# A change to a kernel

A Trainium2 kernel in raw Bass. Each change is traced through the code before it is run; then its result is given, and at the end why.

## The inputs

From the reference program:

~~~python
D_MODEL = 2048
BATCH = 1
SEQ = 256
DEPTH = 1
DEC_BATCH = 8
DEC_SEQ = 8
PAST_LEN = 256
PAGE_SIZE = 128
GLA_HEADS = 4
GLA_DK = 128
GLA_DV = 256
GLA_KW = GLA_HEADS * GLA_DK
GLA_VW = GLA_HEADS * GLA_DV
GLA_RANK = 16
GLA_TAU = 16.0
GLA_CHUNK = 64
FOX_HEADS = 8
FOX_DH = 128
FOX_W = FOX_HEADS * FOX_DH
FOX_BLOCK = 128
D_FF = ((8 * D_MODEL + 3 * 256 - 1) // (3 * 256)) * 256
EPS = 1e-6
IN_SPLITS = (GLA_KW, GLA_KW, GLA_VW, GLA_VW, GLA_RANK, FOX_W, FOX_W, FOX_W, FOX_HEADS, D_MODEL, D_MODEL)
D_IN = 2 * GLA_KW + 2 * GLA_VW + GLA_RANK + 3 * FOX_W + FOX_HEADS + 2 * D_MODEL
kernel_name = 'gla_fox_parallel_hybrid_step'
_drawn_inputs = setup_inputs
def setup_inputs(seed: int = 0) -> dict:
    key = jax.random.key(seed)
    ks = jax.random.split(key, 24)
    f32 = jnp.float32
    n_pages = PAST_LEN // PAGE_SIZE
    n_pool = (DEC_BATCH * n_pages * 5) // 4
    nrm = lambda k, shape, scale: jax.random.normal(k, shape, f32) * scale
    gain = lambda k, shape: 1.0 + 0.02 * jax.random.normal(k, shape, f32)
    page_table = jax.random.permutation(ks[6], n_pool)[: DEC_BATCH * n_pages].reshape(DEC_BATCH, n_pages).astype(jnp.int32)
    return {
        'x_prompt': nrm(ks[0], (BATCH, SEQ, D_MODEL), 1.0),
        'x_sample': nrm(ks[1], (DEC_BATCH, DEC_SEQ, D_MODEL), 1.0),
        'cache_k': nrm(ks[2], (DEPTH, n_pool, PAGE_SIZE, FOX_HEADS, FOX_DH), 1.0),
        'cache_v': nrm(ks[3], (DEPTH, n_pool, PAGE_SIZE, FOX_HEADS, FOX_DH), 1.0),
        'cache_lf': jax.nn.log_sigmoid(2.0 + jax.random.normal(ks[4], (DEPTH, n_pool, PAGE_SIZE, FOX_HEADS), f32)),
        'state_gla': nrm(ks[5], (DEPTH, DEC_BATCH, GLA_HEADS, GLA_DK, GLA_DV), 0.5),
        'page_table': page_table,
        'g_attn': gain(ks[7], (DEPTH, D_MODEL)),
        'w_in': nrm(ks[8], (DEPTH, D_MODEL, D_IN), D_MODEL ** -0.5),
        'w_gla_a2': nrm(ks[9], (DEPTH, GLA_RANK, GLA_KW), GLA_RANK ** -0.5),
        'b_gla_a': nrm(ks[10], (DEPTH, GLA_KW), 0.1),
        'b_fox_f': 2.0 + nrm(ks[11], (DEPTH, FOX_HEADS), 0.1),
        'g_gla_norm': gain(ks[12], (DEPTH, GLA_VW)),
        'w_pa': nrm(ks[13], (DEPTH, GLA_VW, D_MODEL), GLA_VW ** -0.5),
        'w_pb': nrm(ks[14], (DEPTH, FOX_W, D_MODEL), FOX_W ** -0.5),
        'w_o': nrm(ks[15], (DEPTH, D_MODEL, D_MODEL), D_MODEL ** -0.5),
        'g_ffn': gain(ks[16], (DEPTH, D_MODEL)),
        'w_gate': nrm(ks[17], (DEPTH, D_MODEL, D_FF), D_MODEL ** -0.5),
        'w_up': nrm(ks[18], (DEPTH, D_MODEL, D_FF), D_MODEL ** -0.5),
        'w_down': nrm(ks[19], (DEPTH, D_FF, D_MODEL), D_FF ** -0.5),
        'g_final': gain(ks[20], (D_MODEL,)),
    }
def setup_inputs(seed=0):
    import zlib
    import numpy as np
    out = dict(_drawn_inputs(seed))
    spreads = {}
    factors = {'g_gla_norm': 8.0, 'g_ffn': 4.158, 'g_final': 8.266, 'cache_lf': 3.441}
    for name, (base, spread) in spreads.items():
        noise = np.random.default_rng([zlib.crc32(name.encode()), seed]).standard_normal(out[name].shape)
        drawn = base * np.exp(spread * noise) if base else spread * noise
        out[name] = __import__('jax').numpy.asarray(drawn.astype(out[name].dtype))
    for name, factor in factors.items():
        out[name] = (out[name] * factor).astype(out[name].dtype)
    return out
~~~

## The kernel

This version passes the check below. Parts that the changes do not touch are left out, as marked.

~~~python
from contextlib import ExitStack
import numpy as np
import concourse.bass as bass
from concourse import mybir
F32 = mybir.dt.float32
F32R = mybir.dt.float32r
I32 = mybir.dt.int32
I8 = mybir.dt.int8
ALU = mybir.AluOpType
ACT = mybir.ActivationFunctionType
AX = mybir.AxisListType.X
ds = bass.ds
P = 128
EPS = 1e-6
NEVER = -3.0e38
SLOTS = 4
LEAD = 2
UNIT = 8
D, SEQ, NB, NT = 2048, 256, 8, 8
SAMPLE = NB * NT
T = SEQ + SAMPLE
GH, DK, DV = 4, 128, 256
FH, DH = 8, 128
PAGE, PAGES, POOL = 128, 2, 20
RANK = 16
KT = D // P
VT = DV // P
CH = 64
NC = SEQ // CH
CHUNKS, CT = 4, 11
# ... lines 31 to 44 left out
TURNS, JOBS = GH, 20
# ... lines 46 to 52 left out
J_PROJECT = 1
J_MERGE = J_PROJECT + TURNS * JOBS
J_OUT = J_MERGE + 2 * KT
J_FFN = J_OUT + KT
J_CHUNK = 2 * CT + KT
# ... lines 58 to 71 stand in the diff
fox_qk_done fox_v_turned fox_logits_done fox_max_ready fox_tok_copies fox_exp_ready fox_probs_ready
fox_max_s_ready fox_probs_turned fox_probs_t_ready fox_exp_s_ready fox_norm_s_ready fox_probs_s_turned
# ... lines 74 to 85 left out
def hybrid_step(nc, xT, cache_kT, cache_v, cache_lf, state_gla, page_table, gains_in, w_gla_a2, w_narrow, w_project,
                w_merge, w_out, w_gate_up, w_down_a, w_down_b, yT, state_prompt, state_sample, kT, vT, lfT):
    with ExitStack() as ctx:
# ... lines 89 to 93 left out
        a_high = sb("a_high", [P, KT, T], F32R)
        a_low = sb("a_low", [P, KT, T], F32R)
        b_high = sb("b_high", [P, KT, T], F32R)
        b_low = sb("b_low", [P, KT, T], F32R)
        gates = sb("gates", [P, 2 * KT, T])
        fox_qkv = sb("fox_qkv", [P, 2, 3, T])
        rstd_x = sb("rstd_x", [P, T])
        aux = sb("aux", [P, T])
# ... lines 102 to 106 left out
        def part(at, *shape, rows=P, start=0):
            n = 1
            for s in shape:
                n *= s
            v = area[start:start + rows, at:at + n]
            if len(shape) == 2:
                v = v.rearrange("p (a b) -> p a b", a=shape[0])
            return v
# ... lines 115 to 129 stand in the diff
        states_s = part(2048, NB, DV)
        decay = part(4096, T)
# ... lines 132 to 144 left out
        probs_s = part(5248, 2, 5 * SAMPLE)
        o_s = part(5248, 2, DH)
        own_st = part(5504, 2, P, rows=SAMPLE)
# ... lines 148 to 162 stand in the diff
        rtmp = part(960, T)
# ... lines 164 to 169 left out
        ones = sb("ones", [P, P])
        causal = sb("causal", [P, P])
        causal_s = sb("causal_s", [P, 2, SAMPLE])
# ... lines 173 to 178 left out
        gains = sb("gains", [P, 61])
        pages = sb("pages", [1, NB * PAGES], I32)
        c_tok = sb("c_tok", [P, 4, FH])
# ... lines 182 to 184 left out
        def bank(b, a=0, n=512, rows=P):
            return psum[0:rows, b, a:a + n]
        def bank3(b, a, m, n, rows=P):
            return psum[0:rows, b, a:a + m * n].rearrange("p (m n) -> p m n", m=m)
# ... lines 189 to 196 left out
        on = {name: ctx.enter_context(nc.semaphore(name)) for name in SIGNALS}
# ... lines 198 to 200 left out
        def _(sp):
# ... lines 202 to 216 left out
            sp.wait_ge(on["pages_landed"], 16)
            page = []
            for n in range(NB * PAGES):
                page.append(ds(sp.value_load(pages[0:1, n:n + 1], min_val=0, max_val=POOL - 1), 1))
                if n == NB:
                    load(SLOTS, w_project[SLOTS - U_PROJECT])
            for i in range(TURNS):
                for s in range(TURN_UNITS):
# ... lines 225 to 230 stand in the diff
                                         ).then_inc(on["lf_past_landed"], 16)
                    if s == 5:
                        sp.wait_ge(on["fox_pv_done"], 2 * i)
                        sp.dma_start(states_s, state_gla[:, i, :, :].rearrange("b k v -> k b v")
                                     ).then_inc(on["states_landed"], 16)
                    for j, at in enumerate((22, 30)):
                        if at <= s < at + 2:
                            if s == at and j == 0:
                                sp.wait_ge(on["gla_inter_done"], i + 1)
                                sp.wait_ge(on["gla_squares"], 4 * (i + 1))
# ... lines 241 to 277 left out
            for g in range(0, 4, 2):
                sp.wait_ge(on[f"y_ready_{g}"], 1)
                sp.dma_start(yT[:, 4 * g:4 * g + 4, :], gates[:, 8 * g + 4:8 * g + 8, :]).then_inc(on["y_stored"], 16)
            sp.wait_ge(on["y_stored"], 64)
        @block.gpsimd
        def _(pool):
            steps = [0]
            def link(instruction):
                steps[0] += 1
                instruction.then_inc(on["pool_steps"], 1)
                pool.wait_ge(on["pool_steps"], steps[0])
            pool.memset(ones[:, :], 1.0).then_inc(on["ones_ready"], 1)
# ... lines 290 to 301 stand in the diff
            link(pool.affine_select(out=keep_p[0:CH, :], in_=keep_p[0:CH, :], compare_op=ALU.is_ge,
                                    fill=0.0, base=0, pattern=[[1, CH]], channel_multiplier=-1))
            for rows, at in ((P, CH + 32), (CH, 0)):
                keep = keep_s[0:rows, :]
                link(pool.memset(keep, 1.0))
                link(pool.affine_select(out=keep, in_=keep, compare_op=ALU.is_ge, fill=0.0, base=-at,
                                        pattern=[[-NT, 4], [0, NT]], channel_multiplier=1))
                link(pool.affine_select(out=keep, in_=keep, compare_op=ALU.is_ge, fill=0.0, base=at,
                                        pattern=[[1, 32]], channel_multiplier=-1))
            link(pool.memset(own_four[:, :, :], 1.0))
# ... lines 312 to 323 stand in the diff
                link(pool.affine_select(out=causal_t, in_=causal_t, compare_op=ALU.is_ge,
# ... lines 325 to 341 stand in the diff
                    pool.wait_ge(on["fox_qk_done"], head)
                for at in (0, SAMPLE):
                    rows = slice(at, at + SAMPLE)
                    of_batches = ident[rows, rows].rearrange("p (a j h) -> p a j h", a=2, h=FH)[:, :, :, head:head + 1]
                    link(pool.tensor_copy(batch_rows[rows, :, :].rearrange("p a (j x) -> p a j x", j=4),
                                          of_batches.to_broadcast([SAMPLE, 2, 4, 32])))
                pool.sem_inc(on["batch_rows_ready"], 1)
            pool.wait_ge(on["lf_stored"], 16)
# ... lines 350 to 354 left out
        def _(act):
            steps = [0]
            def link(instruction):
                steps[0] += 1
                instruction.then_inc(on["scalar_steps"], 1)
                act.wait_ge(on["scalar_steps"], steps[0])
# ... lines 361 to 368 left out
            def softplus(e, z, name):
# ... lines 370 to 398 stand in the diff
                if s in (11, 12):
# ... lines 400 to 462 left out
            def merged_high(m):
                act.wait_ge(on["merged_ready"], m + 1)
                act.activation(a_high[:, m, :], gates[:, tile_a(m), :], ACT.Copy).then_inc(on["merged_high_ready"], 1)
            def scaled_high(m):
# ... lines 467 to 469 left out
                act.activation(square, gates[:, tile_a(m), :], ACT.Square).then_inc(on["square_ready"], 1)
            def y_feature(m):
                act.wait_ge(on["resid_final"], m + 1)
                act.activation(square, gates[:, tile_a(m), :], ACT.Square).then_inc(on["y_square_ready"], 1)
                act.activation(gates[:, tile_b(m), :], gates[:, tile_a(m), :], ACT.Copy,
# ... lines 475 to 481 stand in the diff
                act.wait_ge(on[f"x_landed_{c}"], 16)
# ... lines 483 to 494 stand in the diff
                    if i == 0:
# ... lines 496 to 540 left out
        def _(dve):
            steps = [0]
            def link(instruction):
                steps[0] += 1
                instruction.then_inc(on["vector_steps"], 1)
                dve.wait_ge(on["vector_steps"], steps[0])
            def prepare(u):
# ... lines 548 to 551 left out
                dve.tensor_tensor(low[:, u % SLOTS, 0:n], raw[:, u % SLOTS, 0:n], high[:, u % SLOTS, 0:n].bitcast(F32),
                                  ALU.subtract).then_inc(on["low_ready"], 1)
# ... lines 554 to 558 left out
            def log_sigmoid(z, e):
# ... lines 560 to 566 stand in the diff
                    last = dve.scalar_tensor_tensor(out=q_dec, in0=out, scalar=DK ** -0.5, in1=q_dec if i else rstd_x[:, :],
                                                    op0=ALU.mult, op1=ALU.mult)
                elif k == K:
                    dve.tensor_tensor(k_inv, out, k_inv, ALU.mult)
                    last = dve.tensor_tensor(k_end_f, out, k_end_f, ALU.mult)
                elif k in (R0, R1):
                    link(dve.tensor_tensor(silu_r[:, k - R0, :], out, rstd_x[:, :], ALU.mult))
                    dve.sem_inc(on["r_ready"], 1)
                    dve.sem_inc(on["jobs_read"], 1)
                    return
                elif k < GATES:
                    j, n = (k - FOX) // 3, (k - FOX) % 3
                    if i:
                        dve.wait_ge(on[f"kv_stored_{j}"], 32 * i)
                    if n == 0:
                        last = dve.scalar_tensor_tensor(out=fox_qkv[:, j, n, :], in0=out, scalar=DH ** -0.5, in1=rstd_x[:, :],
                                                        op0=ALU.mult, op1=ALU.mult)
                    else:
                        last = dve.tensor_tensor(fox_qkv[:, j, n, :], out, rstd_x[:, :], ALU.mult)
                else:
# ... lines 587 to 593 stand in the diff
                    dve.wait_ge(on["x_rstd_rough"], 1)
                    refine(rstd_x[:, :], mean_x, tmp_x)
# ... lines 596 to 611 stand in the diff
                    dve.wait_ge(on["constants_ready"], 1)
# ... lines 613 to 643 stand in the diff
                if s in (28, 29, 37):
                    h = 1 + (28, 29, 37).index(s)
                    link(dve.tensor_tensor_scan(decay_all[:, h, :], scan_gla, z_all[:, h, :], 0.0, ALU.mult, ALU.add))
            def sample_state(b):
                end = SEQ + b * NT + NT - 1
                return dve.scalar_tensor_tensor(out=states_s[:, b, :], in0=states_s[:, b, :], scalar=decay[:, end:end + 1],
                                                in1=bank(2 + 2 * (b % 4 // 2) + b // 4, (b % 2) * DV, DV), op0=ALU.mult, op1=ALU.add)
            def silu(i, j):
# ... lines 652 to 655 left out
                link(dve.scalar_tensor_tensor(out=silu_r[:, j, :], in0=silu_r[:, j, :],
# ... lines 657 to 663 stand in the diff
                    for a, n, t in ((0, NC, CH), (SEQ, NB, NT)):
                        bv = b[:, a:a + n * t].rearrange("p (c t) -> p c t", t=t)
                        link(dve.tensor_tensor(k_end_f[:, a:a + n * t].rearrange("p (c t) -> p c t", t=t),
                                               bv[:, :, t - 1:t].to_broadcast([P, n, t]), bv, ALU.subtract))
                    dve.sem_inc(on["to_end_ready"], 1)
# ... lines 669 to 719 left out
                if s == 20:
                    dve.wait_ge(on["gla_turned_back"], i + 1)
                    dve.tensor_tensor(silu_r[:, :, 0:SEQ], silu_r[:, :, 0:SEQ], psum[:, 6:8, SEQ:2 * SEQ], ALU.mult)
                    for a in range(2):
                        for j in range(VT):
                            of_half = silu_r[:, j, SEQ + 32 * a:SEQ + 32 * a + 32].rearrange("p (b t) -> p b t", t=NT)
                            last = dve.tensor_tensor(of_half, of_half, bank(6 + j, P * a, 160).rearrange("p (b y) -> p b y", y=40)[:, :, 0:NT],
# ... lines 727 to 733 left out
            def fox(i, j, step):
                head = 2 * i + j
                if step == 0:
                    dve.wait_ge(on["gla_low_ready"], i + 1)
                    dve.wait_ge(on["fox_qk_done"], head + 1)
                    for a in range(2):
                        c = c_tok[:, 2 + a, head:head + 1]
                        dve.tensor_scalar(probs_s[:, a, 0:2 * P], bank(4 + a, 0, 2 * P), c, None, ALU.add)
                        last = dve.scalar_tensor_tensor(out=probs_s[:, a, 2 * P:], in0=bank(4 + a, 2 * P, SAMPLE), scalar=c,
# ... lines 743 to 782 left out
                dve.tensor_tensor(a, bank((J_MERGE + m) % 2, 0, T), a, ALU.mult).then_inc(on["jobs_read"], 1)
# ... lines 784 to 788 left out
                dve.sem_inc(on["jobs_read"], 1)
# ... lines 790 to 800 left out
                dve.sem_inc(on["jobs_read"], 1)
# ... lines 802 to 813 left out
            def down_read(c, m, final):
# ... lines 815 to 817 left out
                dve.sem_inc(on["jobs_read"], 1)
                if final:
                    dve.sem_inc(on["resid_final"], 1)
# ... lines 821 to 826 left out
            for c in range(8):
                for k in (2 * c, 2 * c + 1):
                    dve.wait_ge(on["x_high_ready"], k + 1)
# ... lines 830 to 854 stand in the diff
                        fox(i, j, s - at)
# ... lines 856 to 897 left out
                        dve.sem_inc(on["jobs_read"], 1)
# ... lines 899 to 903 left out
                        dve.sem_inc(on["jobs_read"], 1)
# ... lines 905 to 927 left out
        def _(pe):
            def multiply(u, k0, x_high, x_low, b, first, last, ready=None, between=None):
                pe.wait_ge(on["low_ready"], u + 1)
                tiles = tiles_of(u)
                for n in range(tiles):
                    k = k0 + n
                    if ready:
                        ready(k)
                    w_high = high[:, u % SLOTS, n * P:(n + 1) * P]
                    w_low = low[:, u % SLOTS, n * P:(n + 1) * P]
                    pe.matmul(bank(b, 0, T), w_high, x_high[:, k, :], start=first and n == 0, stop=False, skip_group_check=True)
                    pe.matmul(bank(b, 0, T), w_high, x_low[:, k, :], start=False, stop=False, skip_group_check=True)
                    done = pe.matmul(bank(b, 0, T), w_low, x_high[:, k, :], start=False, stop=last and n == tiles - 1,
                                     skip_group_check=True)
                    if n == tiles - 1:
                        done.then_inc(on["units_multiplied"], 1)
                    if between:
                        between(n)
            def turn(out, in_, rows, at=0):
                return pe.transpose(out, in_, ident[at:at + rows, at:at + rows])
# ... lines 948 to 986 stand in the diff
                    pe.wait_ge(on["jobs_read"], J_PROJECT + JOBS * i + K + 1)
# ... lines 988 to 1028 left out
                if s == 15 and n == 2:
# ... lines 1030 to 1035 left out
                    for m in range(2):
                        for r in range(4):
                            rows = slice(32 * r, 32 * r + 32)
# ... lines 1039 to 1049 left out
            def fox(i, j, step, n):
# ... lines 1051 to 1064 left out
                if step == -1 and n == 1:
                    pe.wait_ge(on["keys_landed"], 16 * NB * PAGES * (head + 1))
                    for a in range(2):
# ... lines 1068 to 1071 left out
                        for r in range(4):
                            last = add(psum[32 * r:32 * r + 32, 4 + a, 2 * P:2 * P + SAMPLE], q[:, SEQ + 32 * a:SEQ + 32 * a + 32],
                                       k[:, SEQ:T], stop=r == 3)
                    last.then_inc(on["fox_qk_done"], 1)
# ... lines 1076 to 1081 stand in the diff
                            pe.wait_ge(on["fox_probs_st_ready"], 2 * head)
                    if n < 3:
                        rows = P if n < 2 else SAMPLE
# ... lines 1085 to 1121 left out
                if step == 4 and n == 1:
                    pe.wait_ge(on["values_landed"], 16 * NB * PAGES * (head + 1))
                    for a in range(2):
                        for g in range(PAGES):
                            for r in range(4):
                                last = add(psum[32 * r:32 * r + 32, 4 + a, 0:DH], probs_st[:, PAGES * a + g, 32 * r:32 * r + 32],
                                           values[:, PAGES * (4 * a + r) + g, :], stop=g == 1 and r == 3)
                    last.then_inc(on["fox_spv_done"], 1)
                if step == 5:
# ... lines 1131 to 1136 stand in the diff
                    if n == 1:
                        add(bank(3, P, P), v_tok[:, 0, :], probs_t[:, 1, :], start=True)
# ... lines 1139 to 1152 left out
            for c in range(KT // 2):
                for u, b in ((2 * (c // 4), 6), (2 * (c // 4) + 1, J_PROJECT % 2)):
                    pe.wait_ge(on["low_ready"], u + 1)
                    for k in (2 * c, 2 * c + 1):
                        pe.wait_ge(on["x_low_ready"], k + 1)
# ... lines 1158 to 1163 left out
                        if n == UNIT - 1:
                            done.then_inc(on["units_multiplied"], 1)
            for i in range(TURNS):
# ... lines 1167 to 1175 stand in the diff
                    pe.wait_ge(on["fox_out_read"], FH)
            pe.wait_ge(on["gla_low_ready"], TURNS)
            for m in range(2 * KT):
                job = J_MERGE + m
                pe.wait_ge(on["jobs_read"], job - 1)
# ... lines 1181 to 1186 left out
            for s in range(2 * KT):
                job = J_OUT + s // 2
# ... lines 1189 to 1198 left out
            for c in range(CHUNKS):
                for s in range(4 * CT):
                    job = J_FFN + J_CHUNK * c + s // 2
# ... lines 1202 to 1207 left out
                for m in range(KT):
                    job = J_FFN + J_CHUNK * c + 2 * CT + m
# ... lines 1210 to 1223 left out
def _lay_out(inputs):
# ... lines 1225 to 1243 left out
    gains = np.zeros((P, 61), np.float32)
# ... lines 1245 to 1266 left out
def kernel(**inputs):
# ... lines 1268 to 1280 left out
    def prompt(t, *shape):
# ... lines 1282 to 1287 left out
~~~

## The check

Each version is built for the chip and then run in the instruction-level simulator with its race detector on. The run must end, and the outputs must be finite and agree with the reference within bounds. A version can fail by a data race, a semaphore race, a deadlock, NaN or inf, wrong values, a read of memory that it has not written, or a refusal by the build. The simulator fills memory that was never written with NaN and refuses most reads of bytes that still belong to an earlier tile.

## Change 1, to the kernel above

~~~diff
--- before.py
+++ after.py
@@ -58,14 +58,18 @@
 V0, V1, Q, K, R0, R1, FOX, GATES = 0, 1, 2, 3, 4, 5, 6, 12
 G_ATTN, G_FFN, G_FINAL, G_GLA, B_GLA, B_FOX = 0, KT, 2 * KT, 3 * KT, 3 * KT + GH * VT, 3 * KT + GH * VT + GH
 FOX_AT = (21, 31)
+FIRST_BANK = {J_PROJECT + Q: 3, J_PROJECT + K: 4}
+FIRST_READ = {J_PROJECT + Q: 0, J_PROJECT + K: 0, J_PROJECT + R0: 2, J_PROJECT + R1: 3}
+def bank_of(job):
+    return FIRST_BANK.get(job, job % 2)
 SIGNALS = """
 weights_landed_0 weights_landed_1 weights_landed_2 weights_landed_3 pages_landed gains_landed a2_landed lf_past_landed
 x_landed_0 x_landed_1 x_landed_2 x_landed_3 x_landed_4 x_landed_5 x_landed_6 x_landed_7
 x_back_0 x_back_1 x_back_2 x_back_3 states_landed keys_landed values_landed
 state_prompt_stored state_sample_stored kv_stored_0 kv_stored_1 lf_stored y_stored
 high_ready low_ready units_multiplied jobs_read vector_steps scalar_steps pool_steps
-ones_ready ident_ready constants_ready scan_ready x_high_ready x_low_ready x_squared x_summed x_sum_spread x_mean_ready x_rstd_rough
-z_row_ready e_row_ready lf_rows_ready ga1_ready a2_multiplied z_all_ready e_all_ready c_rows_ready c_turned bias_done causal_turned head_rows_ready bias_ready batch_rows_ready
+ones_ready ident_ready constants_ready scan_ready x_high_ready x_low_ready x_squared x_summed x_summed_pool x_sum_spread x_mean_ready x_rstd_rough
+z_row_ready e_row_ready lf_rows_ready ga1_ready a2_multiplied a2_read causal_read z_all_ready e_all_ready c_rows_ready bias_done head_rows_ready bias_ready batch_rows_ready
 to_end_ready decay_ready gla_turned gla_v_ready gla_attn_ready gla_states_done gla_intra_done gla_sample_done
 gla_states_ready gla_states_s_ready gla_o_done gla_inter_done r_ready swish_exp_ready gla_squares
 gla_mean_ready gla_rstd_rough gla_o_scaled gla_turned_back gla_out_ready gla_high_ready gla_low_ready gla_k_own_ready attn_zeroed own_rows_ready
@@ -115,15 +119,15 @@
         x_raw = gates[:, 0:KT, :]
         decay_all = gates[:, 24:28, :]
         gla_v = gates[:, 28:32, :].rearrange("p a b -> p (a b)")[:, 0:3 * DV].rearrange("p (c v) -> p c v", c=3)
-        squares_x = gates[:, 16:20, :].rearrange("p (c a) b -> p c (a b)", c=2)
-        sum_x = gates[:, 20:22, :].rearrange("p a b -> p (a b)")
+        squares_x = gates[:, 16:32, :].rearrange("p (c a) b -> p c (a b)", c=8)
         mean_x, tmp_x = gates[:, 16, :], gates[:, 17, :]
         z_all, e_all = gates[:, 16:20, :], gates[:, 20:24, :]
         scan_gla = gates[:, 8, :]
-        z_row, e_row, lf_rows = (gates[0:FH, 28 + n, :] for n in range(3))
+        z_row, e_row, lf_rows = (gates[0:FH, 25 + n, :] for n in range(3))
+        c_rows = gates[64:64 + FH, 27, :]
+        spare = gates[:, 9:16, :].rearrange("p a b -> p (a b)")
         attn_p = aux[:, 0:2 * CH].rearrange("p (c t) -> p c t", c=2)
         attn_s = aux[:, 2 * CH:2 * CH + P]
-        c_rows = aux[64:64 + FH, :]
         k_tok = part(0, 2, DK)
         k_own = part(256, 2, DK)
         states = part(1024, NC, DV)
@@ -148,15 +152,15 @@
         probs_st = part(5888, 2 * PAGES, P)
         bias_s = b_high[:, KT - 1, :]
         bias_p = b_low[:, KT - 1, 0:SEQ]
-        scan_fox = part(320, T, rows=FH)
-        ga1 = part(640, T, rows=RANK, start=32)
-        w_a2 = part(960, GH * DK, rows=RANK, start=32)
-        lf_past = part(1472, PAGES, NB * FH)
-        later = part(1600, P)
-        causal_t = part(1728, SAMPLE, rows=SAMPLE)
-        causal_four = part(0, 2, P, rows=SAMPLE)
-        minus_head = part(256, NB * FH)
-        c_four = part(1792, 2, P, rows=FH, start=64)
+        scan_fox = spare[0:FH, 0:T]
+        lf_past = spare[:, 320:448].rearrange("p (g n) -> p g n", g=PAGES)
+        later = spare[:, 448:576]
+        causal_t = spare[0:SAMPLE, 576:640]
+        causal_four = spare[0:SAMPLE, 640:896].rearrange("p (a n) -> p a n", a=2)
+        minus_head = spare[:, 896:960]
+        c_four = spare[64:64 + FH, 960:1216].rearrange("p (a n) -> p a n", a=2)
+        w_a2 = spare[32:32 + RANK, 1216:1728]
+        ga1 = spare[32:32 + RANK, 1728:2048]
         square = part(0, T)
         sum_sq = part(320, T)
         rstd = part(640, T)
@@ -225,6 +229,9 @@
                     u = U_PROJECT + TURN_UNITS * i + s
                     if u > SLOTS:
                         load(u, w_project[u - U_PROJECT])
+                    if i == 0 and s == 6:
+                        sp.wait_ge(on["x_sum_spread"], 1)
+                        sp.wait_ge(on["x_low_ready"], KT)
                     if i == 0 and 6 <= s < 10:
                         for n in range(4 * (s - 6), 4 * (s - 6) + 4):
                             sp.dma_start(lf_past[:, n % PAGES, FH * (n // PAGES):FH * (n // PAGES) + FH], cache_lf[page[n], :, :].rearrange("o k h -> (o k) h")
@@ -290,12 +297,7 @@
             link(pool.memset(ident[:, :], 0.0))
             pool.affine_select(out=ident[:, :], in_=ident[:, :], compare_op=ALU.not_equal, fill=1.0, base=0,
                                pattern=[[-1, P]], channel_multiplier=1).then_inc(on["ident_ready"], 1)
-            link(pool.memset(scan_fox, 1.0))
-            link(pool.memset(scan_fox[:, 0:1], 0.0))
-            link(pool.memset(scan_fox[:, SEQ:T].rearrange("p (c t) -> p c t", t=NT)[:, :, 0:1], 0.0))
-            pool.wait_ge(on["ones_ready"], 1)
-            link(pool.affine_select(out=later, in_=ones[:, :], compare_op=ALU.is_gt, fill=0.0, base=0,
-                                    pattern=[[-1, P]], channel_multiplier=1))
+            pool.memset(aux[:, 0:2 * CH + P], 0.0).then_inc(on["attn_zeroed"], 1)
             link(pool.memset(keep_p[:, :], 1.0))
             link(pool.affine_select(out=keep_p[:, :], in_=keep_p[:, :], compare_op=ALU.is_ge,
                                     fill=0.0, base=CH, pattern=[[1, CH]], channel_multiplier=-1))
@@ -312,12 +314,28 @@
             for base, pattern, mult in ((0, [[-NT, 2], [-80, 2], [-32, 2]], 1), (NT - 1, [[NT, 2], [80, 2], [32, 2]], -1)):
                 link(pool.affine_select(out=own_four[:, :, :], in_=own_four[:, :, :], compare_op=ALU.is_ge,
                                         fill=0.0, base=base, pattern=pattern, channel_multiplier=mult))
+            link(pool.memset(causal[:, :], 0.0))
+            link(pool.affine_select(out=causal[:, :], in_=causal[:, :], compare_op=ALU.is_ge, fill=NEVER,
+                                    base=0, pattern=[[-1, P]], channel_multiplier=1))
+            for c in (2, 4, 6):
+                pool.wait_ge(on["x_squared"], c + 1)
+                link(pool.tensor_tensor(squares_x[:, 0, :], squares_x[:, 0, :], squares_x[:, c, :], ALU.add))
+            pool.sem_inc(on["x_summed_pool"], 1)
+            pool.wait_ge(on["x_low_ready"], KT)
+            pool.wait_ge(on["x_squared"], KT // 2)
+            link(pool.memset(scan_gla, 1.0))
+            link(pool.memset(scan_gla[:, 0:SEQ].rearrange("p (c t) -> p c t", t=CH)[:, :, 0:1], 0.0))
+            pool.memset(scan_gla[:, SEQ:T].rearrange("p (c t) -> p c t", t=NT)[:, :, 0:1], 0.0
+                        ).then_inc(on["scan_ready"], 1)
+            link(pool.memset(scan_fox, 1.0))
+            link(pool.memset(scan_fox[:, 0:1], 0.0))
+            link(pool.memset(scan_fox[:, SEQ:T].rearrange("p (c t) -> p c t", t=NT)[:, :, 0:1], 0.0))
+            pool.wait_ge(on["ones_ready"], 1)
+            link(pool.affine_select(out=later, in_=ones[:, :], compare_op=ALU.is_gt, fill=0.0, base=0,
+                                    pattern=[[-1, P]], channel_multiplier=1))
             link(pool.memset(minus_head, 0.0))
             link(pool.affine_select(out=minus_head, in_=minus_head, compare_op=ALU.not_equal,
                                     fill=-1.0, base=-64, pattern=[[0, NB], [-1, FH]], channel_multiplier=1))
-            link(pool.memset(causal[:, :], 0.0))
-            link(pool.affine_select(out=causal[:, :], in_=causal[:, :], compare_op=ALU.is_ge, fill=NEVER,
-                                    base=0, pattern=[[-1, P]], channel_multiplier=1))
             link(pool.memset(causal_t, 0.0))
             for base, pattern, mult in ((0, [[-NT, NB], [0, NT]], 1), (NT - 1, [[NT, NB], [0, NT]], -1),
                                         (0, [[1, SAMPLE]], -1)):
@@ -325,17 +343,8 @@
                                         fill=NEVER, base=base, pattern=pattern, channel_multiplier=mult))
             link(pool.tensor_copy(causal_four.rearrange("p a (r x) -> p a r x", r=4), four_times(causal_t)))
             pool.sem_inc(on["constants_ready"], 1)
-            pool.wait_ge(on["x_low_ready"], KT)
-            pool.wait_ge(on["x_squared"], KT // 2)
-            link(pool.memset(scan_gla, 1.0))
-            link(pool.memset(scan_gla[:, 0:SEQ].rearrange("p (c t) -> p c t", t=CH)[:, :, 0:1], 0.0))
-            pool.memset(scan_gla[:, SEQ:T].rearrange("p (c t) -> p c t", t=NT)[:, :, 0:1], 0.0
-                        ).then_inc(on["scan_ready"], 1)
             pool.wait_ge(on["lf_rows_ready"], 1)
             pool.dma_start(lfT[:, :], lf_rows).then_inc(on["lf_stored"], 16)
-            pool.wait_ge(on["c_turned"], 1)
-            pool.wait_ge(on["bias_done"], 1)
-            pool.memset(aux[:, 0:2 * CH + P], 0.0).then_inc(on["attn_zeroed"], 1)
             pool.wait_ge(on["scan_ready"], 1)
             for head in range(FH):
                 if head:
@@ -370,29 +379,38 @@
                 link(act.activation(e, z, ACT.Abs))
                 link(act.activation(e, e, ACT.Exp, scale=-1.0))
                 act.activation(e, e, ACT.Ln, bias=1.0).then_inc(on[name], 1)
+            def square_x(c):
+                act.activation(squares_x[:, c, :], x_raw[:, 2 * c:2 * c + 2, :].rearrange("p a b -> p (a b)"), ACT.Square
+                               ).then_inc(on["x_squared"], 1)
             def first_turn(s):
-                if s == 2:
+                if s < 2:
+                    for c in ((2, 3, 4), (5, 6, 7))[s]:
+                        square_x(c)
+                if s == 3:
+                    act.wait_ge(on["x_low_ready"], KT)
+                    act.wait_ge(on["x_squared"], KT // 2)
+                    act.dma_start(w_a2, w_gla_a2[:, :]).then_inc(on["a2_landed"], 16)
+                if s == 4:
                     act.wait_ge(on["x_mean_ready"], 1)
                     link(act.activation(rstd_x[:, :], mean_x, ACT.Ln))
                     act.activation(rstd_x[:, :], rstd_x[:, :], ACT.Exp, scale=-0.5).then_inc(on["x_rstd_rough"], 1)
-                if s == 3:
+                if s == 6:
+                    act.wait_ge(on["z_all_ready"], 1)
+                    softplus(e_all[:, 0, :], z_all[:, 0, :], "e_all_ready")
+                if s == 9:
                     act.wait_ge(on["z_row_ready"], 1)
                     softplus(e_row, z_row, "e_row_ready")
-                if s == 4:
-                    act.wait_ge(on["z_all_ready"], 1)
-                    softplus(e_all[:, 0, :], z_all[:, 0, :], "e_all_ready")
-                if s == 8:
+                if s == 26:
                     act.wait_ge(on["z_all_ready"], 2)
                     softplus(e_all[:, 1:4, :], z_all[:, 1:4, :], "e_all_ready")
             def gla(i, s):
-                if s == (5 if i == 0 else 0):
+                if s == (7 if i == 0 else 0):
                     act.wait_ge(on["to_end_ready"], i + 1)
                     act.activation(decay, decay_all[:, i, :], ACT.Exp, scale=1.0 / 16).then_inc(on["decay_ready"], 1)
                     act.activation(k_inv, decay_all[:, i, :], ACT.Exp, scale=-1.0 / 16).then_inc(on["decay_ready"], 1)
                     act.activation(k_end_f, k_end_f, ACT.Exp, scale=1.0 / 16).then_inc(on["decay_ready"], 1)
                 if s == 10:
                     act.wait_ge(on["gla_turned"], i + 1)
-                    act.wait_ge(on["lf_stored"], 16)
                     act.activation(gla_v[:, 0:2, :], bank3(2, 0, 2, DV), ACT.Copy).then_inc(on["gla_v_ready"], 1)
                     act.activation(gla_v[:, 2, :], bank(3, 0, DV), ACT.Copy).then_inc(on["gla_v_ready"], 1)
                     act.activation(k_tok, bank3(5, 0, 2, DK), ACT.Copy).then_inc(on["gla_v_ready"], 1)
@@ -475,7 +493,6 @@
                                scale=gains[:, G_FINAL + m:G_FINAL + m + 1]).then_inc(on["y_feat_ready"], 1)
             act.preload_act_table_set("natural_log_exp_and_others")
             act.dma_start(gains[:, :], gains_in[:, :]).then_inc(on["gains_landed"], 16)
-            act.dma_start(w_a2, w_gla_a2[:, :]).then_inc(on["a2_landed"], 16)
             prepare(0)
             act.wait_ge(on["gains_landed"], 16)
             for c in range(8):
@@ -483,12 +500,10 @@
                 for k in (2 * c, 2 * c + 1):
                     act.activation(a_high[:, k, :], x_raw[:, k, :], ACT.Copy, scale=gains[:, G_ATTN + k:G_ATTN + k + 1]
                                    ).then_inc(on["x_high_ready"], 1)
-                if c >= 2:
-                    act.wait_ge(on["x_summed"], max(1, c - 2))
-                act.activation(squares_x[:, c % 2, :], x_raw[:, 2 * c:2 * c + 2, :].rearrange("p a b -> p (a b)"), ACT.Square
-                               ).then_inc(on["x_squared"], 1)
                 if c in (0, 3, 4):
                     prepare(1 + (0, 3, 4).index(c))
+            square_x(0)
+            square_x(1)
             for i in range(TURNS):
                 for s in range(TURN_UNITS):
                     prepare(U_PROJECT + TURN_UNITS * i + s + LEAD)
@@ -560,7 +575,7 @@
                 return dve.scalar_tensor_tensor(out=z, in0=z, scalar=0.0, in1=e, op0=ALU.min, op1=ALU.subtract)
             def job_read(i, k):
                 dve.wait_ge(on["units_multiplied"], U_PROJECT + TURN_UNITS * i + 2 * k + 2)
-                out = bank((J_PROJECT + JOBS * i + k) % 2, 0, T)
+                out = bank(bank_of(J_PROJECT + JOBS * i + k), 0, T)
                 if k in (V0, V1):
                     last = dve.tensor_tensor(v_f[:, k - V0, :], out, rstd_x[:, :], ALU.mult)
                 elif k == Q:
@@ -587,7 +602,13 @@
                     last = dve.tensor_tensor(gates[:, 8 * i + k - GATES, :], out, rstd_x[:, :], ALU.mult)
                 last.then_inc(on["jobs_read"], 1)
             def first_turn(s):
-                if s == 2:
+                if s < 2:
+                    for c in ((3,), (5, 7))[s]:
+                        dve.wait_ge(on["x_squared"], c + 1)
+                        link(dve.tensor_tensor(squares_x[:, 1, :], squares_x[:, 1, :], squares_x[:, c, :], ALU.add))
+                    if s == 1:
+                        dve.sem_inc(on["x_summed"], 1)
+                if s == 4:
                     dve.wait_ge(on["x_sum_spread"], 1)
                     link(dve.tensor_scalar(mean_x, bank(7, 0, T), 1.0 / D, EPS, ALU.mult, ALU.add))
                     dve.sem_inc(on["x_mean_ready"], 1)
@@ -596,16 +617,21 @@
                     dve.wait_ge(on["units_multiplied"], 3)
                     dve.tensor_tensor(ga1, psum[32:32 + RANK, 6, 0:T], rstd_x[32:32 + RANK, :], ALU.mult
                                       ).then_inc(on["ga1_ready"], 1)
+                    dve.sem_inc(on["jobs_read"], 1)
+                if s == 6:
+                    dve.wait_ge(on["a2_multiplied"], 1)
+                    dve.tensor_scalar(z_all[:, 0, :], bank(2, 0, T), gains[:, B_GLA:B_GLA + 1], None, ALU.add
+                                      ).then_inc(on["z_all_ready"], 1)
+                if s == 7:
+                    dve.wait_ge(on["e_all_ready"], 1)
+                    dve.wait_ge(on["scan_ready"], 1)
+                    link(log_sigmoid(z_all[:, 0, :], e_all[:, 0, :]))
+                    link(dve.tensor_tensor_scan(decay_all[:, 0, :], scan_gla, z_all[:, 0, :], 0.0, ALU.mult, ALU.add))
+                if s == 9:
                     link(dve.tensor_tensor(z_row, bank(6, 0, T, FH), rstd_x[0:FH, :], ALU.mult))
-                    dve.sem_inc(on["jobs_read"], 1)
                     link(dve.tensor_scalar(z_row, z_row, gains[0:FH, B_FOX:B_FOX + 1], None, ALU.add))
                     dve.sem_inc(on["z_row_ready"], 1)
-                if s == 4:
-                    for h in range(GH):
-                        dve.wait_ge(on["a2_multiplied"], h + 1)
-                        last = dve.tensor_scalar(z_all[:, h, :], bank(2 + h, 0, T), gains[:, B_GLA + h:B_GLA + h + 1], None, ALU.add)
-                        if h in (0, 3):
-                            last.then_inc(on["z_all_ready"], 1)
+                if s == 12:
                     dve.wait_ge(on["e_row_ready"], 1)
                     link(dve.scalar_tensor_tensor(out=lf_rows, in0=z_row, scalar=0.0, in1=e_row, op0=ALU.min, op1=ALU.subtract))
                     dve.sem_inc(on["lf_rows_ready"], 1)
@@ -613,31 +639,29 @@
                     link(dve.tensor_tensor_scan(c_rows, scan_fox, lf_rows, 0.0, ALU.mult, ALU.add))
                     dve.tensor_copy(c_four.rearrange("p a (r x) -> p a r x", r=4), four_times(c_rows[:, SEQ:T])
                                     ).then_inc(on["c_rows_ready"], 1)
-                if s == 5:
-                    dve.wait_ge(on["e_all_ready"], 1)
-                    dve.wait_ge(on["scan_ready"], 1)
-                    link(log_sigmoid(z_all[:, 0, :], e_all[:, 0, :]))
-                    link(dve.tensor_tensor_scan(decay_all[:, 0, :], scan_gla, z_all[:, 0, :], 0.0, ALU.mult, ALU.add))
-                if s == 7:
-                    dve.wait_ge(on["c_turned"], 1)
-                    dve.tensor_copy(c_tok[:, :, :], bank3(2, 0, 4, FH))
+                if s == 19:
                     dve.wait_ge(on["ident_ready"], 1)
                     dve.tensor_tensor(head_rows[:, :], ident[:, 0:FH], ident[:, SAMPLE:SAMPLE + FH], ALU.add
                                       ).then_inc(on["head_rows_ready"], 1)
-                    dve.wait_ge(on["causal_turned"], 1)
-                    dve.tensor_copy(causal_s[:, :, :], bank3(5, 0, 2, SAMPLE))
                     dve.wait_ge(on["bias_done"], 1)
-                    own, prompt = bank(6, 0, SAMPLE, SAMPLE), bank(6, SAMPLE, SEQ, SAMPLE)
+                    own, prompt, past = bank(3, 0, SAMPLE, SAMPLE), bank(3, SAMPLE, SEQ, SAMPLE), bank(2, 256, SEQ, SAMPLE)
                     dve.tensor_copy(bias_s[0:SAMPLE, SEQ:T], own)
+                    dve.tensor_copy(bias_s[0:SAMPLE, 0:SEQ], past)
                     link(dve.tensor_copy(bias_p[0:SAMPLE, :], prompt))
                     dve.tensor_tensor(bias_s[SAMPLE:P, SEQ:T], own, bias_s[0:SAMPLE, SEQ:T].bitcast(F32), ALU.subtract)
-                    dve.tensor_tensor(bias_p[SAMPLE:P, :], prompt, bias_p[0:SAMPLE, :].bitcast(F32), ALU.subtract)
-                if s == 9:
-                    dve.wait_ge(on["bias_done"], 2)
-                    past = bank(7, 0, SEQ, SAMPLE)
-                    link(dve.tensor_copy(bias_s[0:SAMPLE, 0:SEQ], past))
-                    dve.tensor_tensor(bias_s[SAMPLE:P, 0:SEQ], past, bias_s[0:SAMPLE, 0:SEQ].bitcast(F32), ALU.subtract
+                    dve.tensor_tensor(bias_s[SAMPLE:P, 0:SEQ], past, bias_s[0:SAMPLE, 0:SEQ].bitcast(F32), ALU.subtract)
+                    dve.tensor_tensor(bias_p[SAMPLE:P, :], prompt, bias_p[0:SAMPLE, :].bitcast(F32), ALU.subtract
                                       ).then_inc(on["bias_ready"], 1)
+                    dve.tensor_copy(c_tok[:, :, :], bank3(2, 0, 4, FH))
+                    dve.tensor_copy(causal_s[:, :, :], bank3(2, 128, 2, SAMPLE)).then_inc(on["causal_read"], 1)
+                if s in (23, 24, 25):
+                    h = s - 22
+                    dve.wait_ge(on["a2_multiplied"], h + 1)
+                    last = dve.tensor_scalar(z_all[:, h, :], bank(3, 0, T), gains[:, B_GLA + h:B_GLA + h + 1], None, ALU.add)
+                    last.then_inc(on["a2_read"], 1)
+                    if h == 3:
+                        dve.wait_ge(on["a2_read"], 3)
+                        dve.sem_inc(on["z_all_ready"], 1)
                 if s == 27:
                     dve.wait_ge(on["e_all_ready"], 2)
                     link(log_sigmoid(z_all[:, 1:4, :], e_all[:, 1:4, :]))
@@ -657,7 +681,7 @@
                                               scalar=gains[:, G_GLA + 2 * i + j:G_GLA + 2 * i + j + 1],
                                               in1=e, op0=ALU.mult, op1=ALU.mult))
             def gla(i, s):
-                if s == (5 if i == 0 else 0):
+                if s == (7 if i == 0 else 0):
                     if i:
                         dve.wait_ge(on["fox_pv_done"], 2 * i)
                     b = decay_all[:, i, :]
@@ -830,25 +854,22 @@
                     dve.scalar_tensor_tensor(out=a_low[:, k, :], in0=x_raw[:, k, :], scalar=gains[:, G_ATTN + k:G_ATTN + k + 1],
                                              in1=a_high[:, k, :].bitcast(F32), op0=ALU.mult, op1=ALU.subtract
                                              ).then_inc(on["x_low_ready"], 1)
-                dve.wait_ge(on["x_squared"], c + 1)
-                if c == 1:
-                    link(dve.tensor_tensor(sum_x, squares_x[:, 0, :], squares_x[:, 1, :], ALU.add))
-                    dve.sem_inc(on["x_summed"], 1)
-                if c > 1:
-                    link(dve.tensor_tensor(sum_x, sum_x, squares_x[:, c % 2, :], ALU.add))
-                    dve.sem_inc(on["x_summed"], 1)
                 if c in (0, 3, 4):
                     prepare(1 + (0, 3, 4).index(c))
             for i in range(TURNS):
                 for s in range(TURN_UNITS):
+                    if i == 0 and s == 8:
+                        job_read(0, K)
                     prepare(U_PROJECT + TURN_UNITS * i + s + LEAD)
                     if s == 0 and i > 0:
                         job_read(i - 1, JOBS - 1)
-                    if i == 0 and s == 2:
+                    if i == 0 and s == 4:
                         first_turn(s)
-                    if s >= 2 and s % 2 == 0:
+                        job_read(0, V0)
+                        job_read(0, V1)
+                    elif s >= 2 and s % 2 == 0 and (i or s not in (2, 8)):
                         job_read(i, s // 2 - 1)
-                    if i == 0 and s > 2:
+                    if i == 0 and s != 4:
                         first_turn(s)
                     gla(i, s)
                     for j, at in enumerate(FOX_AT):
@@ -948,39 +969,42 @@
             def add(out, lhsT, rhs, start=False, stop=False):
                 return pe.matmul(out, lhsT, rhs, start=start, stop=stop, skip_group_check=True)
             def first_turn(s, n):
-                if s == 2 and n == 0:
+                if s == 4 and n == 0:
                     pe.wait_ge(on["ones_ready"], 1)
-                    pe.wait_ge(on["x_summed"], 7)
-                    add(bank(7, 0, T), ones[:, :], sum_x[:, 0:T], start=True)
-                    add(bank(7, 0, T), ones[:, :], sum_x[:, T:2 * T], stop=True).then_inc(on["x_sum_spread"], 1)
-                if s == 4 and n < GH:
-                    h = n
+                    pe.wait_ge(on["x_summed"], 1)
+                    pe.wait_ge(on["x_summed_pool"], 1)
+                    for c in range(2):
+                        for t in range(2):
+                            last = add(bank(7, 0, T), ones[:, :], squares_x[:, c, t * T:(t + 1) * T], start=c + t == 0, stop=c + t == 2)
+                    last.then_inc(on["x_sum_spread"], 1)
+                if (s, n) in ((5, 4), (22, 4), (23, 4), (24, 4)):
+                    h = (5, 22, 23, 24).index(s)
                     if h == 0:
                         pe.wait_ge(on["a2_landed"], 16)
                         pe.wait_ge(on["ga1_ready"], 1)
-                    pe.matmul(bank(2 + h, 0, T), w_a2[:, h * DK:(h + 1) * DK], ga1, start=True, stop=True
+                    elif h == 1:
+                        pe.wait_ge(on["bias_ready"], 1)
+                    else:
+                        pe.wait_ge(on["a2_read"], h - 1)
+                    pe.matmul(bank(3 if h else 2, 0, T), w_a2[:, h * DK:(h + 1) * DK], ga1, start=True, stop=True
                               ).then_inc(on["a2_multiplied"], 1)
-                if s == 6 and n == 0:
+                if s == 18 and n == 4:
                     pe.wait_ge(on["ident_ready"], 1)
                     pe.wait_ge(on["c_rows_ready"], 1)
+                    pe.wait_ge(on["gla_states_s_ready"], 1)
+                    pe.wait_ge(on["lf_past_landed"], 16 * NB * PAGES)
                     for k in range(2):
                         turn(bank(2, FH * k, FH), c_rows[:, k * P:(k + 1) * P], FH, 64)
                     for a in range(2):
-                        last = turn(bank(2, FH * (2 + a), FH), c_four[:, a, :], FH, 64)
-                    last.then_inc(on["c_turned"], 1)
-                if s == 6 and n == 2:
-                    pe.wait_ge(on["constants_ready"], 1)
+                        turn(bank(2, FH * (2 + a), FH), c_four[:, a, :], FH, 64)
                     for a in range(2):
-                        last = turn(bank(5, SAMPLE * a, SAMPLE), causal_four[:, a, :], SAMPLE)
-                    last.then_inc(on["causal_turned"], 1)
+                        turn(bank(2, 128 + SAMPLE * a, SAMPLE), causal_four[:, a, :], SAMPLE)
                     minus = minus_head[64:64 + FH, :]
-                    add(bank(6, 0, SAMPLE, SAMPLE), minus, c_rows[:, SEQ:T], start=True)
-                    add(bank(6, SAMPLE, SEQ, SAMPLE), minus, c_rows[:, 0:SEQ], stop=True).then_inc(on["bias_done"], 1)
-                if s == 8 and n == 2:
-                    pe.wait_ge(on["lf_past_landed"], 16 * NB * PAGES)
-                    add(bank(7, 0, P, SAMPLE), lf_past[:, 0, :], later, start=True)
-                    add(bank(7, 0, P, SAMPLE), lf_past[:, 1, :], ones[:, :])
-                    add(bank(7, P, P, SAMPLE), lf_past[:, 1, :], later, stop=True).then_inc(on["bias_done"], 1)
+                    add(bank(3, 0, SAMPLE, SAMPLE), minus, c_rows[:, SEQ:T], start=True)
+                    add(bank(3, SAMPLE, SEQ, SAMPLE), minus, c_rows[:, 0:SEQ], stop=True)
+                    add(bank(2, 256, P, SAMPLE), lf_past[:, 0, :], later, start=True)
+                    add(bank(2, 256, P, SAMPLE), lf_past[:, 1, :], ones[:, :])
+                    add(bank(2, 256 + P, P, SAMPLE), lf_past[:, 1, :], later, stop=True).then_inc(on["bias_done"], 1)
             def gla(i, s, n):
                 if s == 9 and n == 1:
                     pe.wait_ge(on["ident_ready"], 1)
@@ -1076,6 +1100,8 @@
                 if step == 0:
                     if n == 0:
                         pe.wait_ge(on["jobs_read"], J_PROJECT + JOBS * i + FOX + 3 * j + 3)
+                        if head == 0:
+                            pe.wait_ge(on["causal_read"], 1)
                         if j == 0:
                             pe.wait_ge(on["gla_states_s_ready"], i + 1)
                         else:
@@ -1131,6 +1157,8 @@
                     if n == 0:
                         pe.wait_ge(on["fox_probs_t_ready"], head + 1)
                         pe.wait_ge(on["fox_tok_copies"], 2 * head + 2)
+                        if head == 0:
+                            pe.wait_ge(on["a2_read"], 3)
                         if j == 1:
                             pe.wait_ge(on["fox_out_read"], head)
                         add(bank(3, 0, P), v_tok[:, 0, :], probs_t[:, 0, :], start=True, stop=True)
@@ -1167,9 +1195,9 @@
                 for s in range(2 if i == 0 else 0, TURN_UNITS):
                     u = U_PROJECT + TURN_UNITS * i + s
                     job = J_PROJECT + JOBS * i + s // 2
-                    if s % 2 == 0 and job > J_PROJECT + 1:
-                        pe.wait_ge(on["jobs_read"], job - 1)
-                    multiply(u, (s % 2) * UNIT, a_high, a_low, job % 2, s % 2 == 0, s % 2 == 1,
+                    if s % 2 == 0 and FIRST_READ.get(job, job - 1) and job > J_PROJECT + 1:
+                        pe.wait_ge(on["jobs_read"], FIRST_READ.get(job, job - 1))
+                    multiply(u, (s % 2) * UNIT, a_high, a_low, bank_of(job), s % 2 == 0, s % 2 == 1,
                              between=lambda n: project_between(i, s, n))
             def fox_ready(k):
                 if k == KT - 1:
~~~

### Trace

1. The hunks in order.
- Constants: `bank_of` sends job 3 (Q) to bank 3 and job 4 (K) to bank 4. `FIRST_READ` is {3:0, 4:0, 5:2, 6:3}. Semaphores `x_summed_pool`, `a2_read` and `causal_read` are new. `c_turned` and `causal_turned` are gone.
- Views: `squares_x` has eight slots in gates 16:32. `z_row`, `e_row` and `lf_rows` move from gates 28..30 to 25..27, rows 0:8. `c_rows` moves to gates[64:72, 27].
- The scan, lf_past, causal and a2 constants move to `spare` (gates 9:16).
- SP adds waits before lf_past. Pool reorders constants, adds three sums and zeroes aux early.
- ACT has `square_x`, a later w_a2 DMA and new first-turn steps, and loses a `lf_stored` wait.
- DVE has new sums, moved reads, and steps 6, 7, 9, 12, 19 and 23 to 25.
- PE has a four-matmul sum, split a2 products, and one bias block at s=18. It also gets the `causal_read` and `a2_read` waits and the new job banks.

2. Job banks. The opening loop fills bank 6 (narrow) and bank 1 (V0), units 0 to 3. V1 goes to bank 0, Q to 3, K to 4, R0 to 1, R1 to 0. DVE increments `jobs_read` at s=4: narrow 1, V0 2, V1 3. Q at s=6 gives 4, K at s=8 gives 5, R0 6. Job 5 waits for 2, so V0 is read; job 6 waits for 3, so V1 is read; job 7 waits for 6, so R0 is read. Each reuse is covered.

3. Can the late reads stall the unit ring? At s=4 DVE runs `prepare(8)`, which reuses unit 4's slot; PE multiplies unit 4 at s=2 without a read wait. V1 needs `units_multiplied` 6, which s=3 gives. K before `prepare(12)` needs 10, units 8 and 9; their low halves were prepared at s=4 and 5. PE at (5,4) wants `ga1_ready`, which DVE gives at s=4 before its job reads. No cycle appears.

4. Squares. ACT writes slots 0 and 1 after its loop, 2, 3, 4 at s=0 and 5, 6, 7 at s=1. DVE waits for 4, then 6 and 8, adding slots 3, 5, 7 to slot 1. Pool waits for 3, 5, 7, adding 2, 4, 6 to slot 0. PE waits for both sums; start is c+t==0 and stop c+t==2, four matmuls. DVE writes `mean_x` (gates 16) only after `x_sum_spread`, so all squares have been consumed by then.

5. `spare` over x_raw. It holds 7*320 = 2240 columns; the last view ends at 2048. Pool and ACT wait for `x_low_ready` 16 and `x_squared` 8 before writing. SP waits for `x_sum_spread`, which follows all squares, and `x_low_ready` 16. `a_low` reads x_raw after `a_high` is made, so both readers are done. The next writer is the gate output of turn 1 (gates 8 to 15), after the a2 products at s=24. The h=3 scan at s=37 reads `scan_gla`, also earlier on DVE's own queue and closed by its `link`, whose increment DVE waits for.

6. The a2 product for head 0 uses bank 2 at s=5; z_all[0] is read at s=6. Heads 1 to 3 share bank 3: head 1 waits for `bias_ready`, whose instruction is the last reader of bank 3 in the bias block. Heads 2 and 3 wait for `a2_read` 1 and 2. Fox step 5 waits for `a2_read` 3 before bank 3. `z_all_ready` becomes 2 after `a2_read` 3, so ACT at s=26 has its data.

7. Bias block. `c_rows_ready` is made at DVE s=12 after `constants_ready`, covering causal_four and later. In bank 2 the transposes sit at 0:32 and 128:256, and the past bias at 256:512. The `start=True` clears bits but not data, so the transposes survive; the last product finds clear bits and overwrites. DVE reads bank 2 until `causal_read`, which fox head 0 awaits. Where `gla_states_s_ready` is incremented is left out, so its place relative to DVE s=19 cannot be checked here.

8. Bank 6 is held until DVE s=9, as z_row is now read after the narrow job's increment. PE's next write of bank 6 lies in left-out gla lines; this stays open.

9. Removed waits. ACT loses `act.wait_ge(on["lf_stored"], 16)`, which guarded the overwrite of gates 30 by gla_v. That overlap is gone, since `lf_rows` is now gates[0:8, 27]. Does anything else write gates 27? `decay_all = gates[:, 24:28, :]` places head 3 exactly there, on all partitions.

10. Follow both accesses. DVE at s=12 fills `lf_rows` and increments `lf_rows_ready`. Pool then runs `pool.dma_start(lfT[:, :], lf_rows).then_inc(on["lf_stored"], 16)`, a DMA that reads gates[0:8, 27]. DVE at s=37 runs `link(dve.tensor_tensor_scan(decay_all[:, h, :], scan_gla, z_all[:, h, :], ...))` with h = 3, which writes gates[0:128, 27]. These bytes overlap on rows 0 to 7, all 320 columns.

11. Is the store's completion before that scan? Per the Trainium skill's page "DMA: Bandwidth & Descriptors", the full completion increment is what tells that a DMA is done; issue tells nothing. The printed wait on `lf_stored` is Pool's, after its eight batch-row rounds. Those rounds increment `batch_rows_ready` before that wait, so that signal carries no completion. The waits that DVE's `first_turn` names at s=23 to 27 are `a2_multiplied`, `a2_read` and `e_all_ready`, all from PE, DVE and ACT; none descends from the DMA. The s=37 branch has no wait before its scan. Some fox lines of DVE are left out, but the only printed guard on a compute engine was the one removed.

12. The other moved rows: z_row (25) and e_row (26) are read by DVE at s=12, and heads 1 and 2 are scanned there at s=28 and 29 by the same engine with links between. c_rows (rows 64:72 of 27) is read by PE at s=18 and closed by `bias_done` at s=19. Only the DMA reader is left open.

13. Weighing: steps 2 to 7 find bank and ring reuse ordered, with the unseen places of steps 7 and 8 open. The one fault on printed lines is the lfT store reading gates 27 against the head-3 decay scan. In time the DMA would probably be long finished, so the values would be right, but no semaphore orders the pair. The race detector is expected to report it first.

Verdict before the run: it fails with a data race (chance of passing: 30 in 100).

### Result

The version failed with a data race.

~~~text
RaceCondition: Single-core race (core 0)
WRITE(gates) without proper synchronization with prior op READ(gates) that updates lf_stored to 16, but this WRITE only waited on lf_stored >= 0. The prior op is SDMA packets on SWDGE queue 0 (qPoolDynamic) engines 0,1,2,3,4,5,6,7 (#0 on engine 0).
Prior Instruction I-2694 :  PL DMACopy wait:S[lf_rows_ready]>=1 out=[dt.float32@out_5_set:[[320, 8], [1, 320]]] in=[dt.float32@gates_set+8640:[[10240, 8], [1, 320]]] queue=qPoolDynamic mode=Copy oob_is_err=True cce_op=AluOpType.bypass single_packet=False ant_dge_precooked=False  update:S[lf_stored]+=16
Current Instruction I-5390 : DVE TensorScalarPtr out=[dt.float32@gates_set+8640:[[10240, 128], [1, 320]]] in=[dt.float32@gates_set+2560:[[10240, 128], [1, 320]], 0, dt.float32@gates_set+6080:[[10240, 128], [1, 320]]] op0=AluOpType.mult reverse0=False op1=AluOpType.add reverse1=False apply_transpose=False is_tensor_scalar_addr=False is_scalar_tensor_tensor=True is_tensor_tensor_scan=True negate_second_output=False  update:S[vector_steps]++1
~~~

## Trying a fix

Steps 9 to 11 found it: I-2694 is Pool's `lfT` store, I-5390 DVE's head-3 scan at s=37, both at `gates` offset 8640 = 27*320. DVE waited on `lf_stored` >= 0; it needs 16, placed before that scan alone.

~~~diff
--- before.py
+++ after.py
@@ -668,4 +668,6 @@
                 if s in (28, 29, 37):
                     h = 1 + (28, 29, 37).index(s)
+                    if h == 3:
+                        dve.wait_ge(on["lf_stored"], 16)
                     link(dve.tensor_tensor_scan(decay_all[:, h, :], scan_gla, z_all[:, h, :], 0.0, ALU.mult, ALU.add))
             def sample_state(b):
~~~

The full count of 16 proves that the store has read `lf_rows` before the scan overwrites row 27. No cycle arises: Pool issues the store after `lf_rows_ready` from s=12 and before its batch-row rounds, so DVE at s=37 waits for nothing that it must itself still produce. Heads 1 and 2 overwrite rows that no DMA reads. The remaining risk is a hidden fault in bank reuse around the left-out `gla` lines of banks 2, 3 and 6. Chance of passing: 80 in 100.

The patched version passed the check.

The run confirms that the missing order was the `lf_rows` overwrite and that the doubts about banks 2, 3 and 6 hid no fault that the check finds; the patched version was not run on a chip. The wait cures the race and keeps the whole change. It gives up only the freedom of the head-3 scan, and of the DVE work queued behind it, to run before the store ends. An ACT wait before its s = 26 softplus, which DVE awaits through `e_all_ready`, would also serve, but earlier.

## Why change 1 failed

A DMA's full completion increment shows that it has finished with its source, and its issue does not; the rule comes from the Trainium skill's page "DMA: Bandwidth & Descriptors". In the first kernel `lf_rows` lay clear of `decay_all`, and ACT's wait on `lf_stored` protected it from `gla_v`.

A chip has the same missing order: a store late enough would send decay sums to `lfT`. The long gap between s = 12 and s = 37 makes that unlikely; not run.

The trace in hindsight. The forecast was right. Step 9 decided it, by asking what else writes gates 27 once the `lf_stored` wait is gone; steps 10 and 11 hold and followed the very pair in the message. Steps 7 and 8 left two doubts on unprinted lines, the place of `gla_states_s_ready` and the next write of bank 6. The patched version differs only by the added wait, so the check finds neither at fault. Step 11 also leaned on unprinted DVE fox lines; the message confirms that none of them had ordered the scan after the store.

To carry over. When a change moves a DMA's source into a slot of a shared buffer, list every view that covers the new bytes. Check that each later writer is ordered after the DMA's full completion count, above all when the old wait on that semaphore is removed. A later DMA writer needs no such wait where each of its packets follows the conflicting read in the same ring.
